# A change to a kernel

A Trainium2 kernel in raw Bass for eight cores. Each change is traced through the code before it is run; then its result is given, and at the end why.

## The inputs

From the reference program:

~~~python
D_MODEL = 1024
BATCH = 1
SEQ = 2048
DEPTH = 1
CHUNK = 64
CONV_WIDTH = 3
D_CONV = D_MODEL
CONV_GROUPS = 16
HEAD_DIM = 64
N_Q_HEADS = 16
N_KV_HEADS = 2
GQA_GROUP = N_Q_HEADS // N_KV_HEADS
D_ATTN = N_Q_HEADS * HEAD_DIM
D_KV = N_KV_HEADS * HEAD_DIM
WINDOW = 128
WINDOW_CHUNKS = WINDOW // CHUNK
RMS_EPS = 1e-6
NEG_INF = -1e30
SPLIT_SIZES = (D_CONV, D_CONV, D_CONV, D_CONV,
               D_ATTN, D_KV, D_KV, D_ATTN,
               D_MODEL, D_MODEL)
SPLIT_POINTS = tuple(int(v) for v in np.cumsum(SPLIT_SIZES)[:-1])
D_IN_PROJ = int(sum(SPLIT_SIZES))
kernel_name = "hybrid_shortconv_swa_sink_gated_merge"
_drawn_inputs = setup_inputs
def setup_inputs(seed: int = 0) -> dict:
    key = jax.random.key(seed)
    ks = jax.random.split(key, 10)
    x = jax.random.normal(ks[0], (BATCH, SEQ, D_MODEL), jnp.float32)
    norm_pre = 1.0 + 0.05 * jax.random.normal(ks[1], (DEPTH, D_MODEL), jnp.float32)
    w_in = jax.random.normal(ks[2], (DEPTH, D_MODEL, D_IN_PROJ), jnp.float32) * D_MODEL ** -0.5
    conv_w = jax.random.normal(ks[3], (DEPTH, CONV_WIDTH, D_CONV), jnp.float32) * CONV_WIDTH ** -0.5
    sinks = 0.5 * jax.random.normal(ks[4], (DEPTH, N_Q_HEADS), jnp.float32)
    w_proj_a = jax.random.normal(ks[5], (DEPTH, D_CONV, D_MODEL), jnp.float32) * D_CONV ** -0.5
    w_proj_b = jax.random.normal(ks[6], (DEPTH, D_ATTN, D_MODEL), jnp.float32) * D_ATTN ** -0.5
    w_out = jax.random.normal(ks[7], (DEPTH, D_MODEL, D_MODEL), jnp.float32) * D_MODEL ** -0.5
    norm_post = 1.0 + 0.05 * jax.random.normal(ks[8], (DEPTH, D_MODEL), jnp.float32)
    return {"x": x, "norm_pre": norm_pre, "w_in": w_in, "conv_w": conv_w, "sinks": sinks,
            "w_proj_a": w_proj_a, "w_proj_b": w_proj_b, "w_out": w_out, "norm_post": norm_post}
def setup_inputs(seed=0):
    import zlib
    import numpy as np
    out = dict(_drawn_inputs(seed))
    spreads = {}
    factors = {'sinks': 8.0}
    for name, (base, spread) in spreads.items():
        noise = np.random.default_rng([zlib.crc32(name.encode()), seed]).standard_normal(out[name].shape)
        drawn = base * np.exp(spread * noise) if base else spread * noise
        out[name] = __import__('jax').numpy.asarray(drawn.astype(out[name].dtype))
    for name, factor in factors.items():
        out[name] = (out[name] * factor).astype(out[name].dtype)
    return out
~~~

## The kernel

This version passes the check below. Parts that the changes do not touch are left out, as marked.

~~~python
from contextlib import ExitStack
import numpy as np
import concourse.bass as bass
from concourse import mybir
CORES = 8
P = 128
D = 1024
KT = D // P
SEQ = 2048
T = SEQ // CORES
NT = T // P
CHUNK = 64
NC = T // CHUNK
HALO = CHUNK
TH = HALO + T
HD = 64
NH = 16
GROUPS = 2
PAIRS = NH // 2
CW = 3
TC = T + CW - 1
SCALE = HD ** -0.5
EPS = 1e-6
NEG = -1e30
WIDE = 512
NWIDE = D // WIDE
PIECE = 1024
RAW, RING = 5, 8
HEAD_JOBS = 6
HEAD_COLS = HEAD_JOBS * P
HEAD_PIECES = KT * HEAD_COLS // PIECE
HEAD_PARTS = [(0, 0, 2 * P), (None, 2 * P, HEAD_COLS)] + [(k, k * HEAD_COLS, (k + 1) * HEAD_COLS) for k in range(1, KT)]
HEAD_AT = [0]
for tile, begin, end in HEAD_PARTS:
    HEAD_AT.append(HEAD_AT[-1] + (tile is not None) * TH + end - begin + (tile == 0) * KT)
HEAD_SPLITS = []
for k in range(KT):
    for begin, end in ((0, 2 * P), (2 * P, HEAD_COLS)) if k < 2 else ((0, HEAD_COLS),):
        HEAD_SPLITS.append((k, begin, end))
SPLIT_PART = [max(n for n, (_, begin, _) in enumerate(HEAD_PARTS) if begin <= k * HEAD_COLS + at) for k, at, _ in HEAD_SPLITS]
SUMS_BESIDE = {HEAD_SPLITS[-4]: (0,), HEAD_SPLITS[-2]: (1,), HEAD_SPLITS[-1]: (2, 3)}
SPLITS_OF = [sum(part <= n for part in SPLIT_PART) for n in range(len(HEAD_PARTS))]
STAGE = 7 * PIECE // 2 + KT
RAW_AT = STAGE + D
GATE_PIECES = (HEAD_PIECES + 1, HEAD_PIECES + 2)
FIRST_RING = HEAD_PIECES + 3
RAW_FIRST = [sum(at < RAW_AT + (slot + 1) * PIECE for at in HEAD_AT[:-1]) * (RAW_AT + slot * PIECE < HEAD_AT[-1])
             for slot in range(RAW)]
WARM = 10
CHANNEL_MAJOR = ("q", "zb", "xa", "c", "za", "b")
CHUNKS = (
    [("kvq", 0)]
    + [(kind, 0) for kind in ("zb", "xa", "c", "za", "b")]
    + [(kind, 1) for kind in ("xa", "c", "za", "b", "q", "zb")]
    + [(kind, c) for c in range(NWIDE) for kind in ("ga", "pa")]
    + [(kind, c) for c in range(NWIDE) for kind in ("gb", "pb")]
)
TOKEN_MAJOR = ("ga", "pa", "gb", "pb")
JOBS, FIRST_JOB, PIECES = [], [], []
for chunk, (kind, at) in enumerate(CHUNKS):
    first = len(PIECES)
    FIRST_JOB.append(len(JOBS))
    if kind == "kvq":
        JOBS += [("v", 0, first, 0), ("k", 0, first, 1)] + [("q", n, first, n) for n in range(4)]
        PIECES += [chunk] * HEAD_PIECES
    elif kind in TOKEN_MAJOR:
        JOBS += [(kind, (at, t), first, t) for t in range(NT)]
        PIECES += [chunk] * 4
    else:
        JOBS += [(kind, at * 4 + n, first, n) for n in range(4)]
        PIECES += [chunk] * 4
FIRST_JOB.append(len(JOBS))
JOB = {(kind, tile): j for j, (kind, tile, _, _) in enumerate(JOBS)}
OUT_PIECE = len(PIECES)
PIECES += [len(CHUNKS)] * 4 + [len(CHUNKS) + 1] * 4
NPIECES = len(PIECES)
BLOCKS = [(HALO + t * P, HALO + (t + 1) * P) for t in range(NT)] + [(0, HALO)]
JOB_BANKS = 4
TURN_BANK, SCORE_BANK, VALUE_BANK = 4, 5, 6
EARLY_BANKS = (0, 1, 2, 3, VALUE_BANK, VALUE_BANK + 1, TURN_BANK, SCORE_BANK)
EARLY = HEAD_JOBS
JOB_BANK = [EARLY_BANKS[j] if j < len(EARLY_BANKS) else (j - EARLY) % JOB_BANKS for j in range(len(JOBS))]
DRAINED_WITH = [j + (kind in CHANNEL_MAJOR and n % 2 == 0) for j, (kind, _, _, n) in enumerate(JOBS)]
RELEASE = [(JOB_BANK[last], sum(DRAINED_WITH[i] == i and JOB_BANK[i] == JOB_BANK[last] for i in range(last + 1)))
           for last in DRAINED_WITH]
SIDE_BY_SIDE = {jobs[0]: jobs for jobs in (range(0, EARLY), range(EARLY, EARLY + 2))}
NORM_JOB, NORM_AFTER = EARLY, EARLY + 2
MEAN_JOB = 4
MEAN_AFTER = EARLY + 1
SQUARES = [(k, k + 1) for k in range(KT)]
ROWS_AT = {28: 0, 36: 1}
DRAINED_BESIDE = {j: [] for j in range(EARLY)}
DRAINED_BESIDE.update((j, [j]) for j in range(EARLY, len(JOBS)))
DRAINED_BESIDE[NORM_JOB] = [0, 1]
SPLIT_BESIDE = {**DRAINED_BESIDE, NORM_JOB: [], 1: [3], 3: [5], 8: [1]}
TURN_V_AFTER = 10
PAIR_STEPS = [tuple(j + n for n in (0, 1, 2, 3, 4, 6, 7)) for j in (13, 20, 28, 35)] + [
    tuple(JOB["q", 4] + n for n in steps) for steps in
    ((2, 3, 4, 5, 6, 8, 9), (5, 6, 7, 8, 8, 10, 11), (8, 9, 10, 11, 11, 12, 13), (10, 11, 12, 13, 13, 14, 15))]
VALUE_STEPS = [tuple(PAIR_STEPS[s][-1] + n for n in steps) for s, steps in ((1, (0, 1, 3)), (3, (0, 1, 3)))] + [
    (PAIR_STEPS[5][-1] + 1, PAIR_STEPS[5][-1] + 2, PAIR_STEPS[5][-1] + 3),
    (PAIR_STEPS[7][-1], PAIR_STEPS[7][-1] + 1, PAIR_STEPS[7][-1] + 2)]
VALUES_BEFORE_SCORES = [sum(values[0] < step[0] for values in VALUE_STEPS) for step in PAIR_STEPS]
SCORES_BEFORE_VALUES = [sum(step[0] <= values[0] for step in PAIR_STEPS) for values in VALUE_STEPS]
SCORES_AFTER, MAX_AT, EXP_AT, SUM_AT, PROBS_AT, TURN_AFTER, TURNED_AT = (
    {j: s for s, j in enumerate(step)} for step in zip(*PAIR_STEPS))
VALUES_AFTER, ATTENDED_AT, UB_AT = ({j: i for i, j in enumerate(step)} for step in zip(*VALUE_STEPS))
GATES = [(kind, tile) for kind, tile, _, n in JOBS if kind in ("za", "zb") and n % 2 == 1]
FIRST_COUNTS = {1: (4, 0, 0, 0, 0, 0), 2: (3, 1, 0, 0)}
HI_COUNTS = {4: (1, 2, 1, 0), 2: (2, 2)}
LO_COUNTS = {4: (0, 2, 1, 1), 2: (1, 3)}
def splits(counts):
    beside = {j: [] for j in range(len(JOBS))}
    for chunk in range(1, len(CHUNKS) + 1):
        pieces = [p for p in range(NPIECES) if PIECES[p] == chunk]
        jobs = range(FIRST_JOB[chunk - 1], FIRST_JOB[chunk])
        for j, n in zip(jobs, FIRST_COUNTS.get(chunk, counts[len(jobs)] if len(jobs) in counts else ())):
            beside[j] += pieces[:n]
            pieces = pieces[n:]
    return beside
HI_BESIDE = splits(HI_COUNTS)
LO_BESIDE = splits(LO_COUNTS)
def build_program():
    nc = bass.Bass("TRN2", target_bir_lowering=False)
    f32, f32r = mybir.dt.float32, mybir.dt.float32r
    ACT, ALU, AX = mybir.ActivationFunctionType, mybir.AluOpType, mybir.AxisListType
    def dram(name, shape, kind="ExternalInput"):
        return nc.dram_tensor(name, shape, f32, kind=kind).ap()
    head = [dram(f"head{n}", [P, HEAD_AT[n + 1] - HEAD_AT[n]]) for n in range(len(HEAD_PARTS))]
    x_own = dram("x_own", [NT, P, D])
    pieces = dram("pieces", [NPIECES - HEAD_PIECES, P, PIECE])
    small = dram("small", [P, CW * KT + PAIRS + 1])
    norm_post = dram("norm_post", [1, D])
    out = dram("out", [NT, P, D], kind="ExternalOutput")
    ctx = ExitStack()
    def sb(name, shape, dt=f32):
        return ctx.enter_context(nc.sbuf_tensor(name, shape, dt))
    def sem(name):
        return ctx.enter_context(nc.semaphore(name))
    early = sb("early", [P, RAW_AT + RAW * PIECE])
    w_raw = early[:, RAW_AT:].rearrange("p (r n) -> p r n", r=RAW)
    w_hi, w_lo = sb("w_hi", [P, RING, PIECE], f32r), sb("w_lo", [P, RING, PIECE], f32r)
    h_hi, h_lo = sb("h_hi", [P, KT, TH], f32r), sb("h_lo", [P, KT, TH], f32r)
    ua_hi, ua_lo = sb("ua_hi", [P, KT, T], f32r), sb("ua_lo", [P, KT, T], f32r)
    m_hi, m_lo = ua_hi, ua_lo
    ub_hi, ub_lo = sb("ub_hi", [P, KT, T], f32r), sb("ub_lo", [P, KT, T], f32r)
    queries = sb("queries", [P, 4, NC, P], f32r)
    keys = sb("keys", [P, GROUPS, 2, TH], f32r)
    v_hi, v_lo = sb("v_hi", [P, NC, P], f32r), sb("v_lo", [P, NC, P], f32r)
    probs = sb("probs", [P, 2, NC, P])
    pt_hi, pt_lo = sb("pt_hi", [P, GROUPS, NC, P], f32r), sb("pt_lo", [P, GROUPS, NC, P], f32r)
    gate_b = sb("gate_b", [P, KT, T])
    gate_raw = gate_b[:, :, :].rearrange("p k n -> p (k n)").rearrange("p (r n) -> p r n", n=PIECE)
    y = gate_b[:, :, :].rearrange("p k n -> p (k n)").rearrange("p (t d) -> p t d", t=NT)
    stage = early[:, 0:STAGE]
    gpre = early[:, 0:KT]
    def xt(k, n=1):
        at = HEAD_AT[[tile for tile, _, _ in HEAD_PARTS].index(k)] + (k == 0) * KT
        return early[:, at:at + n * TH]
    def head_raw(c):
        k, begin, end = HEAD_SPLITS[c]
        n = SPLIT_PART[c]
        at = HEAD_AT[n + 1] - HEAD_PARTS[n][2] + k * HEAD_COLS
        return early[:, at + begin:at + end]
    def head_split(ring, c):
        k, begin, end = HEAD_SPLITS[c]
        return ring[:, 0:HEAD_PIECES, :].rearrange("p r n -> p (r n)")[:, k * HEAD_COLS + begin:k * HEAD_COLS + end]
    v_turned, k_normed = stage[:, 0:TH], stage[:, TH:2 * TH]
    xa_s = stage[:, 0:4 * TC].rearrange("p (k n) -> p k n", k=4)
    cx = stage[:, 4 * TC:8 * TC].rearrange("p (k n) -> p k n", k=4)
    conv = stage[:, 8 * TC:8 * TC + 4 * T].rearrange("p (k n) -> p k n", k=4)
    merged = stage[:, 0:NT * D].rearrange("p (t d) -> p t d", t=NT)
    part_b = stage[:, NT * D:NT * (D + WIDE)].rearrange("p (t n) -> p t n", t=NT)
    gates = sb("gates", [P, 4, T])
    tanh_wide = gates[:, :, :].rearrange("p k n -> p (k n)").rearrange("p (t n) -> p t n", t=NT)
    x_rows = sb("x_rows", [P, NT, D])
    gpost = early[:, STAGE:RAW_AT]
    consts = sb("consts", [P, CW * KT + PAIRS + 1])
    taps = consts[:, 0:CW * KT].rearrange("p (w k) -> p w k", w=CW)
    sink = consts[:, CW * KT:CW * KT + PAIRS]
    halo_mask = consts[:, CW * KT + PAIRS:]
    nsink = sb("nsink", [P, PAIRS])
    mhalf = sb("mhalf", [P, len(BLOCKS)])
    x_ms, x_rstd, half_rstd = (sb(n, [P, len(BLOCKS)]) for n in ("x_ms", "x_rstd", "half_rstd"))
    row_squares = x_rows[:, :, :].rearrange("p t d -> p (t d)")
    last_squares = gates[:, :, :].rearrange("p k n -> p (k n)")
    row_sums = row_squares[:, 0:TH]
    def squares_of(k, n):
        at = row_squares[:, k * TH:(k + n) * TH] if k < KT - 2 else last_squares[:, (k - KT + 2) * TH:(k - KT + 2 + n) * TH]
        return at
    rstd, rstd2 = sb("rstd", [P, TH]), sb("rstd2", [P, TH])
    q_scale, q_nscale, top = (sb(n, [P, NC]) for n in ("q_scale", "q_nscale", "top"))
    ident = sb("ident", [P, P])
    twin = sb("twin", [P, 2, P])
    mx, negm, esum, esink, den, rden = (sb(n, [P, NC]) for n in ("mx", "negm", "esum", "esink", "den", "rden"))
    out_sq = sb("out_sq", [P, NT * NWIDE + 1])
    out_ms, out_rstd = sb("out_ms", [P, NT]), sb("out_rstd", [P, NT])
    bank = ctx.enter_context(nc.psum_tensor("bank", [P, 8, WIDE], f32))
    gate_raw_loaded = [sem(f"gate_raw_loaded{n}") for n in range(len(GATE_PIECES))]
    raw_loaded = [sem(f"raw_loaded{n}") for n in range(RAW)]
    head_hi_ready, head_lo_ready = sem("head_hi_ready"), sem("head_lo_ready")
    head_loaded = [sem(f"head_loaded{n}") for n in range(len(HEAD_PARTS))]
    rows_loaded = [sem(f"rows_loaded{n}") for n in range(NT)]
    consts_loaded, gpost_loaded = map(sem, ("consts_loaded", "gpost_loaded"))
    pool_set, ident_ready, twin_ready, nsink_ready = map(sem, ("pool_set", "ident_ready", "twin_ready", "nsink_ready"))
    xsq_done, sums_added, means_done, xms_ready, xrs_ready, rstd_spread, rstd_ready, rstd2_ready = map(
        sem, ("xsq_done", "sums_added", "means_done", "xms_ready", "xrs_ready", "rstd_spread", "rstd_ready", "rstd2_ready"))
    hhi_ready, hlo_ready = map(sem, ("hhi_ready", "hlo_ready"))
    whi_ready, wlo_ready = sem("whi_ready"), sem("wlo_ready")
    job_done = sem("job_done")
    bank_free = [sem(f"bank_free{n}") for n in range(8)]
    khi_ready, klo_ready, vT_done, vhi_ready, vlo_ready = map(
        sem, ("khi_ready", "klo_ready", "vT_done", "vhi_ready", "vlo_ready"))
    qhi_ready, tanh_ready, gate_ready = map(sem, ("qhi_ready", "tanh_ready", "gate_ready"))
    tap2_done, tap1_done, conv_done, gated_ready, tanh_normed = map(
        sem, ("tap2_done", "tap1_done", "conv_done", "gated_ready", "tanh_normed"))
    uahi_ready, ualo_ready = sem("uahi_ready"), sem("ualo_ready")
    scores_done, low_copied, scores_added, masked, max_ready, top_ready, negm_ready, exp_done = map(
        sem, ("scores_done", "low_copied", "scores_added", "masked", "max_ready", "top_ready", "negm_ready", "exp_done"))
    den_ready, rden_ready, probs_ready, pT_done, pthi_ready, ptlo_ready = map(
        sem, ("den_ready", "rden_ready", "probs_ready", "pT_done", "pthi_ready", "ptlo_ready"))
    values_done, attended, ubhi_ready, ublo_ready = map(sem, ("values_done", "attended", "ubhi_ready", "ublo_ready"))
    msum_ready, mT_done, mhi_ready, mlo_ready = map(sem, ("msum_ready", "mT_done", "mhi_ready", "mlo_ready"))
    rows_done, osq_done, oms_added, ors_ready, y_ready, res_added = map(
        sem, ("rows_done", "osq_done", "oms_added", "ors_ready", "y_ready", "res_added"))
    stored = sem("stored")
    def out_bank(t, begin, end):
        if (t, begin, end) == OUT_PARTS[-1]:
            return bank[:, TURN_BANK, 0:end - begin]
        c = begin // WIDE
        return bank[:, OUT_BANK[t][c], begin - c * WIDE:end - c * WIDE]
    def f(ap):
        return ap.bitcast(f32)
    def raw_slot(p):
        return RAW - 1 if p == HEAD_PIECES else (p - FIRST_RING) % RAW
    def raw_turn(p):
        return sum(raw_slot(o) == raw_slot(p) for o in (HEAD_PIECES, *range(FIRST_RING, p + 1)))
    def raw_of(p):
        return gate_raw[:, GATE_PIECES.index(p), :] if p in GATE_PIECES else w_raw[:, raw_slot(p), :]
    def raw_signal(p):
        if p in GATE_PIECES:
            return gate_raw_loaded[GATE_PIECES.index(p)], 16
        return raw_loaded[raw_slot(p)], 16 * raw_turn(p)
    def wlo_count(p):
        return p + 1 - HEAD_PIECES
    def job_bank(j):
        return bank[:, JOB_BANK[j], :]
    def pair_banks(j, n):
        return bank[:, JOB_BANK[j] - 1:JOB_BANK[j] + 1, TC - n:TC]
    def drained(j):
        return bank_free[RELEASE[j][0]], RELEASE[j][1]
    def frees(j):
        return bank_free[RELEASE[j][0]]
    def twice(ap):
        return ap.unsqueeze(1).to_broadcast([P, 2, ap.shape[1]])
    def piece_tile(ring, first, k, columns, wide=WIDE):
        per = PIECE // wide
        at = k % per * wide
        return ring[:, (first + k // per) % RING, at + columns.start:at + columns.stop]
    OUT_PARTS = [(0, 0, WIDE), (0, WIDE, D), (1, 0, WIDE), (1, WIDE, WIDE + WIDE // 2), (1, WIDE + WIDE // 2, D)]
    STORED_PARTS = [(t, begin, begin + WIDE) for t in range(NT) for begin in range(0, D, WIDE)]
    OUT_BANK = ((VALUE_BANK, VALUE_BANK + 1), (JOB_BANK[-4], JOB_BANK[-3]))
# ... lines 263 to 266 left out
    with ctx, nc.Block() as block:
        @block.sync
        def _(sp):
            def load(p):
                if p in GATE_PIECES:
                    pass
                elif raw_turn(p) == 1 and RAW_FIRST[raw_slot(p)]:
                    sp.wait_ge(head_lo_ready, SPLITS_OF[RAW_FIRST[raw_slot(p)] - 1])
                    sp.wait_ge(xsq_done, RAW_FIRST[raw_slot(p)] - 1)
                elif raw_turn(p) > 1:
                    sp.wait_ge(wlo_ready, wlo_count(p - RAW if p >= FIRST_RING + RAW else HEAD_PIECES))
                sp.dma_start(raw_of(p), pieces[p - HEAD_PIECES]).then_inc(raw_signal(p)[0], 16)
# ... lines 279 to 296 left out
        def _(pe):
            def three(dst, stationary, moving, first, last):
                (s_hi, s_lo), (v_hi_, v_lo_) = stationary, moving
                for n, (s, v) in enumerate(((s_hi, v_hi_), (s_hi, v_lo_), (s_lo, v_hi_))):
                    mm = nc.tensor.matmul(dst, s, v, start=first and n == 0, stop=last and n == 2)
                return mm
            def channel_tile(j, k, tokens):
                first, n = JOBS[j][2:]
                if n == 0 and k % 2 == 0:
                    pe.wait_ge(wlo_ready, wlo_count(first + k // 2))
                cols = slice(n * P, (n + 1) * P)
                return three(job_bank(j)[:, 0:tokens.stop - tokens.start], [piece_tile(w, first, k, cols) for w in (w_hi, w_lo)],
                             [h[:, k, tokens] for h in (h_hi, h_lo)], k == 0, k == KT - 1)
            def channel_job(j, tokens):
                for k in range(KT):
                    mm = channel_tile(j, k, tokens)
                mm.then_inc(job_done, 1)
            def channel_jobs(jobs, tokens):
                for k in range(KT):
                    for j in jobs:
                        mm = channel_tile(j, k, tokens)
                        if k == KT - 1:
                            mm.then_inc(job_done, 1)
            def head_tile(j, k):
                at = k * HEAD_COLS + j * P
                tokens = slice(0 if j < 2 else TH - TC, TH)
                return (job_bank(j)[:, 0:tokens.stop - tokens.start],
                        [w[:, 0:HEAD_PIECES, :].rearrange("p r n -> p (r n)")[:, at:at + P] for w in (w_hi, w_lo)],
                        [h[:, k, tokens] for h in (h_hi, h_lo)])
# ... lines 326 to 340 left out
            def token_job(j, first, t, halves, at):
                for k in range(KT):
                    if t == 0 and k % 2 == 0:
                        pe.wait_ge(wlo_ready, wlo_count(first + k // 2))
                    mm = three(job_bank(j), [u[:, k, at + t * P:at + (t + 1) * P] for u in halves],
                               [piece_tile(w, first, k, slice(0, WIDE)) for w in (w_hi, w_lo)], k == 0, k == KT - 1)
                mm.then_inc(job_done, 1)
            def values_turned():
                pe.wait_ge(*drained(JOB["v", 0]))
                pe.wait_ge(*drained(EARLY + 1))
                for c in range(NC):
                    mm = nc.tensor.transpose(bank[:, TURN_BANK, c * P:(c + 1) * P],
                                             v_turned[:, c * CHUNK:(c + 2) * CHUNK], ident[:, :])
                mm.then_inc(vT_done, 1)
            def scores(s):
                pe.wait_ge(*drained(JOB["q", s]))
                pe.wait_ge(klo_ready, 1)
                if s:
                    pe.wait_ge(scores_added, s)
# ... lines 360 to 368 left out
            def probs_turned(s):
                pe.wait_ge(probs_ready, s + 1)
                if s:
                    pe.wait_ge(ptlo_ready, s)
                else:
                    pe.wait_ge(vlo_ready, 1)
                for c in range(NC):
                    mm = nc.tensor.transpose(bank[:, TURN_BANK, c * P:(c + 1) * P], probs[:, s % 2, c, :], ident[:, :])
                mm.then_inc(pT_done, 1)
            def values(i):
                pe.wait_ge(ptlo_ready, 2 * i + 2)
                if i:
                    pe.wait_ge(attended, i)
                else:
                    for j in range(JOB_BANKS, EARLY):
                        pe.wait_ge(*drained(j))
                pe.wait_ge(scores_added, SCORES_BEFORE_VALUES[i])
                for c in range(NC):
                    mm = three(values_bank[:, c, :, :], [v[:, c, :] for v in (v_hi, v_lo)],
                               [pt[:, :, c, :] for pt in (pt_hi, pt_lo)], True, True)
                mm.then_inc(values_done, 1)
            def merged_turned(c, t):
                n = c * NT + t
                pe.wait_ge(msum_ready, n + 1)
                if n >= 2:
                    pe.wait_ge(mlo_ready, n - 1)
                for k in range(4):
                    at = c * WIDE + k * P
                    mm = nc.tensor.transpose(bank[:, TURN_BANK + n % 2, k * P:(k + 1) * P],
                                             merged[:, t, at:at + P], ident[:, :])
                mm.then_inc(mT_done, 1)
            def row_means():
                pe.wait_ge(sums_added, 4)
                for n, (begin, end) in enumerate(BLOCKS):
                    mm = nc.tensor.matmul(bank[0:end - begin, TURN_BANK, TH + 2 * n:TH + 2 * n + 2], row_sums[:, begin:end],
                                          mhalf[:, 0:2], start=True, stop=True)
                mm.then_inc(means_done, 1)
            def norm_spread():
                pe.wait_ge(xrs_ready, 1)
                pe.wait_ge(*drained(EARLY - 1))
                for n, (begin, end) in enumerate(BLOCKS):
                    mm = nc.tensor.matmul(bank[:, VALUE_BANK, begin:end], x_rstd[:, n:n + 1].to_broadcast([P, P]),
                                          ident[:, 0:end - begin], start=True, stop=True)
                pe.wait_ge(twin_ready, 1)
                for n in range(2):
                    mm = nc.tensor.matmul(bank[:, VALUE_BANK, TH + n:TH + NC:2], twin[:, n, :], x_rstd[:, 0:NT],
                                          start=True, stop=True)
                mm.then_inc(rstd_spread, 1)
# ... lines 417 to 419 left out
            for j, (kind, tile, first, n) in enumerate(JOBS):
# ... lines 421 to 442 left out
                if j == NORM_AFTER:
                    norm_spread()
                if j == TURN_V_AFTER:
                    values_turned()
                if j in TURN_AFTER:
# ... lines 448 to 456 left out
            def out_part(t, begin, end, half):
                c = begin // WIDE
                for k in range(half * 4, half * 4 + 4):
                    p = OUT_PIECE + half * 4 + c * 2 + k % 4 // 2
                    pe.wait_ge(wlo_ready, wlo_count(p))
                    pe.wait_ge(mlo_ready, half * NT + t + 1)
                    at = k % 2 * WIDE - c * WIDE
                    cols = slice(at + begin, at + end)
                    mm = three(out_bank(t, begin, end), [m[:, k, t * P:(t + 1) * P] for m in (m_hi, m_lo)],
                               [w[:, p % RING, cols] for w in (w_hi, w_lo)], k == 0, k == KT - 1)
                return mm
# ... lines 468 to 480 left out
        def _(act):
            A = nc.scalar
            def head_hi(c):
                A.activation(head_split(w_hi, c), head_raw(c), ACT.Copy).then_inc(head_hi_ready, 1)
            def split_hi(p):
                act.wait_ge(*raw_signal(p))
                if p >= RING:
                    act.wait_ge(job_done, FIRST_JOB[PIECES[p - RING] + 1])
                A.activation(w_hi[:, p % RING, :], raw_of(p), ACT.Copy).then_inc(whi_ready, 1)
            def copy_low(s):
                act.wait_ge(scores_done, s + 1)
                if s >= 2:
                    act.wait_ge(pT_done, s - 1)
                A.activation(pair_probs[:, s % 2, :, :, :], scores_banks[:, :, :, 1, :], ACT.Copy).then_inc(low_copied, 1)
            def exponentials(s):
                act.wait_ge(negm_ready, s + 1)
                for c in range(NC):
                    A.activation(probs[:, s % 2, c, :], probs[:, s % 2, c, :], ACT.Exp, bias=negm[:, c:c + 1],
                                 scale=q_scale[:, c:c + 1], accum_out=esum[:, c:c + 1])
                A.activation(esink[:, :], negm[:, :], ACT.Exp, bias=sink[:, s:s + 1]).then_inc(exp_done, 1)
            def probabilities(s):
                act.wait_ge(rden_ready, s + 1)
                for c in range(NC):
                    i_ = A.activation(probs[:, s % 2, c, :], probs[:, s % 2, c, :], ACT.Copy, scale=rden[:, c:c + 1])
                i_.then_inc(probs_ready, 1)
            def probs_hi(s):
                act.wait_ge(pT_done, s + 1)
                if s >= 2:
                    act.wait_ge(values_done, s // 2)
                A.activation(pt_hi[:, s % 2, :, :].rearrange("p c n -> p (c n)"), bank[:, TURN_BANK, :],
                             ACT.Copy).then_inc(pthi_ready, 1)
            def ub_high(i):
                act.wait_ge(attended, i + 1)
                A.activation(ub_hi[:, 2 * i:2 * i + 2, :], gate_b[:, 2 * i:2 * i + 2, :], ACT.Copy,
                             scale=0.5).then_inc(ubhi_ready, 1)
            def merged_hi(c, t):
                n = c * NT + t
                act.wait_ge(mT_done, n + 1)
                A.activation(m_hi[:, c * 4:c * 4 + 4, t * P:(t + 1) * P],
                             bank[:, TURN_BANK + n % 2, :].rearrange("p (k n) -> p k n", n=P), ACT.Copy,
                             scale=0.5).then_inc(mhi_ready, 1)
            def x_squares(n):
                k, end = SQUARES[n]
                A.activation(squares_of(k, end - k), xt(k, end - k), ACT.Square).then_inc(xsq_done, 1)
            def norm_forms():
                A.activation(q_scale[:, :], bank[:, VALUE_BANK, TH:TH + NC], ACT.Copy, scale=SCALE)
                A.activation(q_nscale[:, :], bank[:, VALUE_BANK, TH:TH + NC], ACT.Copy, scale=-SCALE)
                A.activation(half_rstd[:, :], x_rstd[:, :], ACT.Copy, scale=0.5)
                A.activation(rstd2[:, :], bank[:, VALUE_BANK, 0:TH], ACT.Square).then_inc(rstd2_ready, 1)
# ... lines 530 to 580 left out
            for j, (kind, tile, first, n) in enumerate(JOBS):
# ... lines 582 to 587 left out
                if j in UB_AT:
                    ub_high(UB_AT[j])
                if j == TURN_V_AFTER + 1:
                    act.wait_ge(vT_done, 1)
                    A.activation(v_hi[:, :, :].rearrange("p c n -> p (c n)"), bank[:, TURN_BANK, :],
                                 ACT.Copy).then_inc(vhi_ready, 1)
                before, at_before = JOBS[j - 1][0:2]
                ahead = int(before in ("b", "c") and at_before % 2 == 1)
                for p in HI_BESIDE[j][:ahead]:
                    split_hi(p)
                if before == "c" and at_before % 2 == 1:
                    act.wait_ge(*drained(j - 1))
                    if at_before >= 4:
                        act.wait_ge(ualo_ready, (at_before - 4) // 2 + 1)
                    for i in (at_before - 1, at_before):
                        A.activation(conv[:, i % 4, :], cx[:, i % 4, CW - 1:], ACT.Copy,
                                     scale=taps[:, CW - 1, i:i + 1]).then_inc(tap2_done, 1)
                if before == "b" and at_before % 2 == 1:
                    act.wait_ge(*drained(j - 1))
                    A.activation(ua_hi[:, at_before - 1:at_before + 1, :], conv[:, at_before % 4 - 1:at_before % 4 + 1, :],
                                 ACT.Copy, scale=0.5).then_inc(uahi_ready, 1)
                if kind == "pb" and tile == (1, 0):
                    merged_hi(0, 1)
                if kind == "gb" and tile == (1, 0):
                    merged_hi(0, 0)
                for p in HI_BESIDE[j][ahead:]:
                    split_hi(p)
                if j == NORM_JOB:
                    act.wait_ge(rstd_spread, 1)
                    A.activation(rstd[:, :], bank[:, VALUE_BANK, 0:TH], ACT.Copy).then_inc(rstd_ready, 1)
                if j == NORM_JOB + 1:
                    norm_forms()
                if j in PROBS_AT:
                    probabilities(PROBS_AT[j])
                for d in SPLIT_BESIDE[j]:
                    act_part(d, *JOBS[d][0:2])
            for p in range(OUT_PIECE + 4, NPIECES):
                split_hi(p)
                if p == OUT_PIECE + 5:
                    merged_hi(1, 0)
            merged_hi(1, 1)
            for n, (t, begin, end) in enumerate(OUT_PARTS):
                act.wait_ge(rows_done, n + 1)
                A.activation(merged[:, t, begin:end], out_bank(t, begin, end), ACT.Square, scale=D ** -0.5,
                             accum_out=out_sq[:, n:n + 1]).then_inc(osq_done, 1)
        @block.vector
        def _(dve):
            V = nc.vector
            def head_lo(c):
                dve.wait_ge(head_hi_ready, c + 1)
                V.tensor_tensor(head_split(w_lo, c), head_raw(c), f(head_split(w_hi, c)), ALU.subtract).then_inc(head_lo_ready, 1)
            def split_lo(p):
                dve.wait_ge(whi_ready, wlo_count(p))
                V.tensor_tensor(w_lo[:, p % RING, :], raw_of(p), f(w_hi[:, p % RING, :]),
                                ALU.subtract).then_inc(wlo_ready, 1)
            def maxima(s, step):
                if step == 0:
                    dve.wait_ge(low_copied, s + 1)
                    V.tensor_tensor(pair_probs[:, s % 2, :, :, :], scores_banks[:, :, :, 0, :], pair_probs[:, s % 2, :, :, :],
                                    ALU.add).then_inc(scores_added, 1)
                elif step == 1:
                    dve.wait_ge(scores_added, s + 1)
                    V.tensor_scalar(probs[:, s % 2, 0, 0:CHUNK], probs[:, s % 2, 0, 0:CHUNK], halo_mask, None,
                                    ALU.add).then_inc(masked, 1)
                    dve.wait_ge(masked, s + 1)
                    V.tensor_reduce(mx[:, :], probs[:, s % 2, :, :], AX.X, ALU.max).then_inc(max_ready, 1)
                elif step == 2:
                    dve.wait_ge(max_ready, s + 1)
                    V.tensor_tensor(top[:, :], mx[:, :], q_nscale[:, :], ALU.mult).then_inc(top_ready, 1)
                else:
                    dve.wait_ge(nsink_ready, 1)
                    dve.wait_ge(top_ready, s + 1)
                    V.tensor_scalar(negm[:, :], top[:, :], nsink[:, s:s + 1], None, ALU.min).then_inc(negm_ready, 1)
            def sums(s, step):
                if step == 0:
                    dve.wait_ge(exp_done, s + 1)
                    V.tensor_tensor(den[:, :], esum[:, :], esink[:, :], ALU.add).then_inc(den_ready, 1)
                else:
                    dve.wait_ge(den_ready, s + 1)
                    V.reciprocal(rden[:, :], den[:, :]).then_inc(rden_ready, 1)
            def probs_lo(s):
                dve.wait_ge(pthi_ready, s + 1)
                V.tensor_tensor(pt_lo[:, s % 2, :, :].rearrange("p c n -> p (c n)"), bank[:, TURN_BANK, :],
                                f(pt_hi[:, s % 2, :, :]).rearrange("p c n -> p (c n)"), ALU.subtract).then_inc(ptlo_ready, 1)
            def attend(i):
                dve.wait_ge(values_done, i + 1)
                dve.wait_ge(gate_ready, GATES.index(("zb", 2 * i + 1)) + 1)
                for g in range(GROUPS):
                    r = slice(g * HD, (g + 1) * HD)
                    gate = gate_b[r, 2 * i:2 * i + 2, :].rearrange("p a (c n) -> p c a n", n=CHUNK)
                    got = values_bank[r, :, g, :].rearrange("p c (a n) -> p c a n", a=2)
                    i_ = V.tensor_tensor(gate, got, gate, ALU.mult)
                i_.then_inc(attended, 1)
            def ub_low(i):
                dve.wait_ge(ubhi_ready, i + 1)
                V.scalar_tensor_tensor(ub_lo[:, 2 * i:2 * i + 2, :], gate_b[:, 2 * i:2 * i + 2, :], 0.5,
                                       f(ub_hi[:, 2 * i:2 * i + 2, :]), ALU.mult, ALU.subtract).then_inc(ublo_ready, 1)
            def convolve(last):
                for i in (last - 1, last):
                    dve.wait_ge(tap2_done, i + 1)
                    V.scalar_tensor_tensor(conv[:, i % 4, :], cx[:, i % 4, 1:1 + T], taps[:, 1, i:i + 1], conv[:, i % 4, :],
                                           ALU.mult, ALU.add).then_inc(tap1_done, 1)
                for i in (last - 1, last):
                    dve.wait_ge(tap1_done, i + 1)
                    V.scalar_tensor_tensor(conv[:, i % 4, :], cx[:, i % 4, 0:T], taps[:, 0, i:i + 1], conv[:, i % 4, :],
                                           ALU.mult, ALU.add).then_inc(conv_done, 1)
            def ua_low(i):
                dve.wait_ge(uahi_ready, i // 2 + 1)
                V.scalar_tensor_tensor(ua_lo[:, i - 1:i + 1, :], conv[:, i % 4 - 1:i % 4 + 1, :], 0.5,
                                       f(ua_hi[:, i - 1:i + 1, :]), ALU.mult, ALU.subtract).then_inc(ualo_ready, 1)
            def merged_lo(c, t):
                n = c * NT + t
                dve.wait_ge(mhi_ready, n + 1)
                V.scalar_tensor_tensor(m_lo[:, c * 4:c * 4 + 4, t * P:(t + 1) * P],
                                       bank[:, TURN_BANK + n % 2, :].rearrange("p (k n) -> p k n", n=P), 0.5,
                                       f(m_hi[:, c * 4:c * 4 + 4, t * P:(t + 1) * P]), ALU.mult,
                                       ALU.subtract).then_inc(mlo_ready, 1)
            def x_mean():
                dve.wait_ge(means_done, 1)
                means = bank[:, TURN_BANK, TH:TH + 2 * len(BLOCKS)].rearrange("p (n w) -> p n w", w=2)[:, :, 0]
                V.tensor_scalar(x_ms[:, 0:NT], means[:, 0:NT], -2.0 / D, EPS, ALU.mult, ALU.add).then_inc(xms_ready, 1)
                V.tensor_scalar(x_ms[0:HALO, NT:], means[0:HALO, NT:], -2.0 / D, EPS, ALU.mult, ALU.add).then_inc(xms_ready, 1)
            def sum_squares(step):
                tiles = (4, 6, 8, 8)[step]
                dve.wait_ge(xsq_done, [end for _, end in SQUARES].index(tiles) + 1)
                if step:
                    dve.wait_ge(sums_added, step)
                pair, half = row_squares[:, 0:2 * TH], row_squares[:, TH:2 * TH]
                if step < 3:
                    V.tensor_tensor(pair, pair, squares_of(tiles - 2, 2), ALU.add).then_inc(sums_added, 1)
                else:
                    V.tensor_tensor(row_sums, row_sums, half, ALU.add).then_inc(sums_added, 1)
            def first_part(j, kind, tile):
                if kind in ("q", "ga", "gb") or DRAINED_WITH[j] != j:
                    return
                n = JOBS[j][3]
                pair = slice(n - 1, n + 1)
                dve.wait_ge(job_done, j + 1)
                if kind == "v":
                    dve.wait_ge(rstd_ready, 1)
                    V.tensor_tensor(v_turned[:, :], job_bank(j)[:, 0:TH], rstd[:, :], ALU.mult).then_inc(frees(j), 1)
                elif kind == "k":
                    V.tensor_tensor(k_normed[:, :], job_bank(j)[:, 0:TH], rstd[:, :], ALU.mult).then_inc(frees(j), 1)
                elif kind in ("zb", "za"):
                    before = [gate for gate, _ in GATES[:GATES.index((kind, tile))]]
                    if before and before[-1] == "za":
                        dve.wait_ge(gated_ready, before.count("za"))
                    elif before:
                        dve.wait_ge(gate_ready, len(before))
                    V.tensor_tensor(gates[:, 2:4, :], pair_banks(j, T), twice(rstd[:, HALO:]), ALU.mult).then_inc(frees(j), 1)
                elif kind == "xa":
                    dve.wait_ge(rstd2_ready, 1)
                    V.tensor_tensor(xa_s[:, pair, :], pair_banks(j, TC), twice(rstd2[:, TH - TC:]), ALU.mult).then_inc(frees(j), 1)
                elif kind == "c":
                    dve.wait_ge(*drained(JOB["xa", tile]))
                    V.tensor_tensor(cx[:, pair, :], pair_banks(j, TC), xa_s[:, pair, :], ALU.mult).then_inc(frees(j), 1)
                elif kind == "b":
                    dve.wait_ge(gated_ready, tile // 2 + 1)
                    V.tensor_tensor(conv[:, pair, :], pair_banks(j, T), conv[:, pair, :], ALU.mult).then_inc(frees(j), 1)
                else:
                    c, t = tile
                    cols = slice(c * WIDE, (c + 1) * WIDE)
                    if kind == "pa":
                        dve.wait_ge(tanh_normed, c * NT + t + 1)
                        V.scalar_tensor_tensor(merged[:, t, cols], tanh_wide[:, t, :], x_rstd[:, t:t + 1], job_bank(j),
                                               ALU.add, ALU.mult).then_inc(frees(j), 1)
                    else:
                        dve.wait_ge(*drained(JOB["gb", tile]))
                        V.scalar_tensor_tensor(part_b[:, t, :], tanh_wide[:, t, :], 1.0, job_bank(j),
                                               ALU.add, ALU.mult).then_inc(frees(j), 1)
                        dve.wait_ge(*drained(j))
                        V.tensor_tensor(merged[:, t, cols], merged[:, t, cols], part_b[:, t, :],
                                        ALU.add).then_inc(msum_ready, 1)
            def second_part(j, kind, tile):
                if DRAINED_WITH[j] != j:
                    return
                if kind == "k":
                    dve.wait_ge(khi_ready, 1)
                    for g in range(GROUPS):
                        r = slice(g * HD, (g + 1) * HD)
                        for half in range(2):
                            i_ = V.tensor_tensor(keys[half * HD:(half + 1) * HD, g, 1, :], k_normed[r, :],
                                                 f(keys[r, g, 0, :]), ALU.subtract)
                    i_.then_inc(klo_ready, 1)
                elif kind == "q":
                    q = pair_banks(j, T).rearrange("p b (c n) -> p b c n", n=CHUNK)
                    for a in range(2):
                        r, cols = slice(a * HD, (a + 1) * HD), slice(a * CHUNK, (a + 1) * CHUNK)
                        pair = slice(tile % 4 - 1, tile % 4 + 1)
                        dve.wait_ge(qhi_ready, tile // 2 * 2 + a + 1)
                        i_ = V.tensor_tensor(queries[(1 - a) * HD:(2 - a) * HD, pair, :, cols], q[r],
                                             f(queries[r, pair, :, cols]), ALU.subtract)
                    i_.then_inc(frees(j), 1)
                elif kind in ("zb", "za"):
                    dve.wait_ge(tanh_ready, GATES.index((kind, tile)) + 1)
                    V.scalar_tensor_tensor(gate_b[:, tile - 1:tile + 1, :] if kind == "zb" else gates[:, 2:4, :], gates[:, 0:2, :],
                                           1.0, gates[:, 2:4, :], ALU.add, ALU.mult).then_inc(gate_ready, 1)
                elif kind == "c":
                    convolve(tile)
            def third_part(j, kind, tile):
                if kind != "za" or tile % 2 == 0:
                    return
                dve.wait_ge(gate_ready, GATES.index((kind, tile)) + 1)
                dve.wait_ge(conv_done, tile + 1)
                pair = slice(tile % 4 - 1, tile % 4 + 1)
                V.tensor_tensor(conv[:, pair, :], conv[:, pair, :], gates[:, 2:4, :], ALU.mult).then_inc(gated_ready, 1)
            for c, (k, begin, _) in enumerate(HEAD_SPLITS):
                if begin == 0:
                    dve.wait_ge(hhi_ready, k + 1)
                    V.scalar_tensor_tensor(h_lo[:, k, :], xt(k), gpre[:, k:k + 1], f(h_hi[:, k, :]), ALU.mult,
                                           ALU.subtract).then_inc(hlo_ready, 1)
                head_lo(c)
                if HEAD_SPLITS[c] in SUMS_BESIDE:
                    for step in SUMS_BESIDE[HEAD_SPLITS[c]]:
                        sum_squares(step)
            dve.wait_ge(consts_loaded, 16)
            V.tensor_scalar(nsink[:, :], sink, -1.0, None, ALU.mult).then_inc(nsink_ready, 1)
            for j, (kind, tile, first, n) in enumerate(JOBS):
                if j == MEAN_JOB:
                    x_mean()
                if j in MAX_AT:
                    maxima(MAX_AT[j], 0)
                if j in SUM_AT:
                    sums(SUM_AT[j], 0)
                before = SPLIT_BESIDE.get(j - 1, [])
                for d in before:
                    if JOBS[d][0] == "q":
                        second_part(d, *JOBS[d][0:2])
                if j in UB_AT:
                    ub_low(UB_AT[j])
                for p in LO_BESIDE[j][:1]:
                    split_lo(p)
                if j in SUM_AT:
                    sums(SUM_AT[j], 1)
                if j in MAX_AT:
                    maxima(MAX_AT[j], 1)
                if j in TURNED_AT and kind in CHANNEL_MAJOR:
                    probs_lo(TURNED_AT[j])
                for p in LO_BESIDE[j][1:]:
                    split_lo(p)
                if j in TURNED_AT and kind in TOKEN_MAJOR:
                    probs_lo(TURNED_AT[j])
                if j in ATTENDED_AT:
                    attend(ATTENDED_AT[j])
                if j > 1 and JOBS[j - 2][0] == "b" and JOBS[j - 2][1] % 2 == 1:
                    ua_low(JOBS[j - 2][1])
                if kind == "pb" and tile == (1, 0):
                    merged_lo(0, 0)
                for d in before:
                    if JOBS[d][0] != "q":
                        second_part(d, *JOBS[d][0:2])
                if j in MAX_AT:
                    maxima(MAX_AT[j], 2)
                for d in before:
                    third_part(d, *JOBS[d][0:2])
                if j in MAX_AT:
                    maxima(MAX_AT[j], 3)
                for d in DRAINED_BESIDE[j]:
                    first_part(d, *JOBS[d][0:2])
                if j == TURN_V_AFTER + 5:
                    dve.wait_ge(vhi_ready, 1)
                    V.tensor_tensor(v_lo[:, :, :].rearrange("p c n -> p (c n)"), bank[:, TURN_BANK, :],
                                    f(v_hi[:, :, :]).rearrange("p c n -> p (c n)"), ALU.subtract).then_inc(vlo_ready, 1)
                if kind == "pb" and tile == (1, 0):
                    merged_lo(0, 1)
            for p in range(OUT_PIECE + 4, NPIECES):
                split_lo(p)
                if p == OUT_PIECE + 5:
                    merged_lo(1, 0)
                if p == OUT_PIECE + 6:
                    merged_lo(1, 1)
            dve.wait_ge(gpost_loaded, 16)
            for n, (t, begin, end) in enumerate(OUT_PARTS):
                first = [part[0] for part in OUT_PARTS].index(t)
                last = n + 1 == len(OUT_PARTS) or OUT_PARTS[n + 1][0] != t
                dve.wait_ge(osq_done, n + 1)
                if n == first + 1:
                    V.tensor_scalar(out_ms[:, t:t + 1], out_sq[:, first:n], out_sq[:, n:n + 1], EPS, ALU.add,
                                    ALU.add).then_inc(oms_added, 1)
                elif n > first:
                    dve.wait_ge(oms_added, n - t - 1)
                    V.tensor_tensor(out_ms[:, t:t + 1], out_ms[:, t:t + 1], out_sq[:, n:n + 1], ALU.add).then_inc(oms_added, 1)
                V.tensor_tensor(y[:, t, begin:end], out_bank(t, begin, end), gpost[:, begin:end], ALU.mult).then_inc(y_ready, 1)
                if last:
                    dve.wait_ge(ors_ready, t + 1)
                    dve.wait_ge(rows_loaded[t], 16)
                    dve.wait_ge(y_ready, n + 1)
                    for t_, begin, end in STORED_PARTS:
                        if t_ == t:
                            V.scalar_tensor_tensor(x_rows[:, t, begin:end], y[:, t, begin:end], out_rstd[:, t:t + 1],
                                                   x_rows[:, t, begin:end], ALU.mult, ALU.add).then_inc(res_added, 1)
        @block.gpsimd
        def _(pool):
            G = nc.gpsimd
            G.memset(x_ms[:, :], 1.0).then_inc(pool_set, 1)
            G.memset(mhalf[:, :], -0.5).then_inc(pool_set, 1)
            G.memset(ident[:, :], 0.0).then_inc(pool_set, 1)
            pool.wait_ge(pool_set, 3)
            G.affine_select(out=ident[:, :], in_=ident[:, :], compare_op=ALU.not_equal, fill=1.0, base=0,
                            pattern=[[-1, P]], channel_multiplier=1).then_inc(ident_ready, 1)
            pool.wait_ge(ident_ready, 1)
            G.tensor_copy(twin[:, :, :].rearrange("p r (a n) -> p r a n", a=2),
                          ident[:, :].rearrange("p (r n) -> p r n", r=2).unsqueeze(2).to_broadcast([P, 2, 2, CHUNK])
                          ).then_inc(twin_ready, 1)
            pool.wait_ge(xms_ready, 2)
            G.tensor_tensor(x_rstd[:, :], x_ms[:, :], mhalf[:, :], ALU.pow).then_inc(xrs_ready, 1)
            for t in range(NT):
                pool.wait_ge(oms_added, sum(part[0] <= t for part in OUT_PARTS) - t - 1)
                G.tensor_tensor(out_rstd[:, t:t + 1], out_ms[:, t:t + 1], mhalf[:, 0:1], ALU.pow).then_inc(ors_ready, 1)
    return nc
def lay_out(inputs):
    a = {name: np.asarray(value, dtype=np.float32) for name, value in inputs.items()}
    w_in = a["w_in"][0]
    widths = (D, D, D, D, D, GROUPS * HD, GROUPS * HD, D, D, D)
    starts = np.cumsum((0,) + widths)
    xa, b, c, za, q, k, v, zb, ga, gb = (w_in[:, s:s + n] for s, n in zip(starts, widths))
    q = q.reshape(D, GROUPS, PAIRS // 2, 2 * HD).transpose(0, 2, 1, 3).reshape(D, D)
    zb = zb.reshape(D, GROUPS, NH // GROUPS, HD).transpose(0, 2, 1, 3).reshape(D, D)
    pb = a["w_proj_b"][0].reshape(GROUPS, NH // GROUPS, HD, D).transpose(1, 0, 2, 3).reshape(D, D)
    by_kind = {"q": q, "zb": zb, "xa": xa, "c": c, "za": za, "b": b, "ga": ga, "gb": gb,
               "pa": a["w_proj_a"][0], "pb": pb, "out": a["w_out"][0]}
    def cut(w):
        per = PIECE // w.shape[1]
        return list(w.reshape(-1, per, P, w.shape[1]).transpose(0, 2, 1, 3).reshape(-1, P, PIECE))
    laid = []
    for kind, at in CHUNKS:
        if kind != "kvq":
            laid += cut(by_kind[kind][:, at * WIDE:(at + 1) * WIDE])
    for half in range(2):
        for at in range(NWIDE):
            laid += cut(by_kind["out"][half * WIDE:(half + 1) * WIDE, at * WIDE:(at + 1) * WIDE])
    pieces = np.ascontiguousarray(np.stack(laid))
    kvq = np.concatenate([v, k, q[:, 0:4 * P]], axis=1).reshape(KT, P, HEAD_COLS).transpose(1, 0, 2).reshape(P, KT * HEAD_COLS)
    def by_partition(vector):
        return vector.reshape(-1, P).T
    heads = a["sinks"][0].reshape(GROUPS, PAIRS // 2, 2).transpose(1, 0, 2).reshape(PAIRS, 2)
    vectors = [by_partition(a["conv_w"][0, w]) for w in range(CW)]
    vectors.append(np.repeat(heads.T, CHUNK, axis=0))
    x = a["x"].reshape(SEQ, D)
    padded = np.concatenate([np.zeros((HALO, D), np.float32), x])
    maps = []
    for core in range(CORES):
        mask = np.full((P, 1), NEG if core == 0 else 0.0, np.float32)
        own = padded[core * T:core * T + TH].T.reshape(KT, P, TH).transpose(1, 0, 2)
        head = [np.concatenate(([] if k is None else [own[:, k]]) + [kvq[:, begin:end]], axis=1)
                for k, begin, end in HEAD_PARTS]
        head[0] = np.concatenate([by_partition(a["norm_pre"][0]), head[0]], axis=1)
        maps.append({
            **{f"head{n}": np.ascontiguousarray(part) for n, part in enumerate(head)},
            "x_own": np.ascontiguousarray(x[core * T:(core + 1) * T].reshape(NT, P, D)),
            "pieces": pieces,
            "small": np.ascontiguousarray(np.concatenate(vectors + [mask], axis=1)),
            "norm_post": np.ascontiguousarray(a["norm_post"]),
        })
    return maps
def kernel(x, norm_pre, w_in, conv_w, sinks, w_proj_a, w_proj_b, w_out, norm_post):
    from concourse.bass_utils import run_bass_kernel_spmd
    maps = lay_out({"x": x, "norm_pre": norm_pre, "w_in": w_in, "conv_w": conv_w, "sinks": sinks,
                    "w_proj_a": w_proj_a, "w_proj_b": w_proj_b, "w_out": w_out, "norm_post": norm_post})
    res = run_bass_kernel_spmd(build_program(), maps, core_ids=list(range(CORES)))
    return np.concatenate([res.results[core]["out"].reshape(T, D) for core in range(CORES)]).reshape(1, SEQ, D)
~~~

## The check

Each version is built for the chip and then run in the instruction-level simulator with its race detector on. The run must end, and the outputs must be finite and agree with the reference within bounds. A version can fail by a data race, a semaphore race, a deadlock, NaN or inf, wrong values, a read of memory that it has not written, or a refusal by the build. The simulator fills memory that was never written with NaN and refuses most reads of bytes that still belong to an earlier tile.

## Change 1, to the kernel above

~~~diff
--- before.py
+++ after.py
@@ -92,7 +92,7 @@
 DRAINED_BESIDE = {j: [] for j in range(EARLY)}
 DRAINED_BESIDE.update((j, [j]) for j in range(EARLY, len(JOBS)))
 DRAINED_BESIDE[NORM_JOB] = [0, 1]
-SPLIT_BESIDE = {**DRAINED_BESIDE, NORM_JOB: [], 1: [3], 3: [5], 8: [1]}
+SPLIT_BESIDE = {**DRAINED_BESIDE, NORM_JOB: [], 1: [3], 3: [5], 8: [], 9: [1, 9]}
 TURN_V_AFTER = 10
 PAIR_STEPS = [tuple(j + n for n in (0, 1, 2, 3, 4, 6, 7)) for j in (13, 20, 28, 35)] + [
     tuple(JOB["q", 4] + n for n in steps) for steps in
@@ -737,6 +737,7 @@
                     V.tensor_tensor(gates[:, 2:4, :], pair_banks(j, T), twice(rstd[:, HALO:]), ALU.mult).then_inc(frees(j), 1)
                 elif kind == "xa":
                     dve.wait_ge(rstd2_ready, 1)
+                    dve.wait_ge(klo_ready, 1)
                     V.tensor_tensor(xa_s[:, pair, :], pair_banks(j, TC), twice(rstd2[:, TH - TC:]), ALU.mult).then_inc(frees(j), 1)
                 elif kind == "c":
                     dve.wait_ge(*drained(JOB["xa", tile]))
@@ -844,7 +845,7 @@
                     maxima(MAX_AT[j], 3)
                 for d in DRAINED_BESIDE[j]:
                     first_part(d, *JOBS[d][0:2])
-                if j == TURN_V_AFTER + 5:
+                if j == TURN_V_AFTER + 7:
                     dve.wait_ge(vhi_ready, 1)
                     V.tensor_tensor(v_lo[:, :, :].rearrange("p c n -> p (c n)"), bank[:, TURN_BANK, :],
                                     f(v_hi[:, :, :]).rearrange("p c n -> p (c n)"), ALU.subtract).then_inc(vlo_ready, 1)
~~~

### Trace

1. The diff.
- Hunk 1: `SPLIT_BESIDE` becomes `8: [], 9: [1, 9]`. The second treatment of job 1 (k) moves one job later on ScalarE (`act_part`) and VectorE (`second_part`). It touches `keys`, `k_normed`, `khi_ready` and `klo_ready`.
- Hunk 2: the xa branch of `first_part` gains `dve.wait_ge(klo_ready, 1)` before it writes `xa_s`.
- Hunk 3: the `v_lo` subtraction moves from j == 15 to j == 17. It touches `TURN_BANK` (4), `v_hi`, `v_lo`, `vhi_ready` and `vlo_ready`.

2. Job numbers: v 0, k 1, q 2 to 5, zb 6 to 9, xa 10 to 13, c 14 to 17, za 18 to 21. The old dictionary had 9: [9] from `DRAINED_BESIDE`; the new one keeps job 9 in its list, so its tanh and gate work is still done. Job 8 has n = 2 and `DRAINED_WITH` 9. `second_part` returns at once for it, and the pair is handled under 9. Whether `act_part(8)` would do anything is hidden, but the old list for 8 was [1] and did not contain 8 either.

3. VectorE uses `before = SPLIT_BESIDE.get(j - 1, [])`. At j = 9 it is now empty; at j = 10 it is [1, 9]. The k part waits `khi_ready` 1, subtracts four times and increments `klo_ready` to 1. Then job 9 waits `tanh_ready` 2. ScalarE at j = 9 issues `act_part(1)` and then `act_part(9)`. Both engines keep the same order, k before zb.

4. Could this be a cycle? `act_part` is left out. Its k input `k_normed` was written at VectorE j = 6, where `DRAINED_BESIDE[6] = [0, 1]`. The job 9 input comes from `first_part(9)` at VectorE j = 9, which waits `job_done` 10 and `gate_ready` 1. That gate comes from `second_part(7)` at j = 8. None of these waits needs `khi_ready` or `klo_ready`, so ScalarE gets through j = 9 and VectorE gets through j = 10.

5. Does the later read of `k_normed` meet an overwrite? `k_normed` is stage columns 320 to 640. `xa_s` with TC = 258 covers 0 to 516 for its first pair and 516 to 1032 for its second. The first write is at j = 11, since job 10 returns (`DRAINED_WITH` 11). VectorE has by then waited `khi_ready` at j = 10, which covers the ScalarE read. The added `klo_ready` wait covers VectorE's own last read; the Trainium skill's PSUM page calls the VectorE queue strict FIFO, so the three earlier subtractions precede it.

6. Could the added wait block? The increment is issued at j = 10 on the same queue, ahead of the wait at j = 11. At jobs 13, 27 and 29 the semaphore already stands at 1. It has one increment, so no other increment can meet the wait.

7. `v_turned` (columns 0 to 320) is also overwritten at j = 11. The transposes follow job 10 on TensorE, and `first_part(11)` waits `job_done` 12. Matmuls complete in program order, so those reads are done. This is unchanged.

8. First consumer of the low keys: `scores(0)` after job 13 waits `klo_ready` 1. VectorE at j = 10 needs nothing from TensorE past job 9. The delayed increment arrives without a cycle. The middle of `scores` is left out, but this wait is printed.

9. Hunk 3: who may touch bank 4 between jobs 15 and 17? `PAIR_STEPS[0]` is (13, 14, 15, 16, 17, 19, 20). Jobs from 8 on use banks 0 to 3. The next printed writer is `probs_turned(0)` after job 19, which waits `vlo_ready` 1. `scores_banks` is defined in left-out lines. The next scores after pair 0 come at job 20, behind that same wait, while `scores(0)` at 13 could already precede the old read at 15. The move therefore opens no new overlap with scores.

10. At j = 17 VectorE runs `first_part(17)` behind `job_done` 18, then waits `vhi_ready` 1, given by ScalarE at j = 11. TensorE reaches job 19 before needing `vlo_ready`; VectorE needs only job 17. No cycle forms.

11. Consumers of `v_lo`: `values(0)`, after job 27, follows `probs_turned(0)` on the same TensorE queue, so the write is already observed. `v_hi` has one printed writer. VectorE's neighbours at j = 15 to 17 work on `xa_s`, `cx`, sums and weight splits, none of which uses v.

12. Operands are unchanged: the v subtraction takes one PSUM input, and the key subtraction takes two SBUF inputs on the same partitions `r`. No space is added.

13. Weighing: the riskiest access is the xa write over `k_normed` at j = 11, only one iteration after its last reads. `khi_ready` and the new `klo_ready` wait close it. The later bank 4 read is closed by `vlo_ready` before `probs_turned(0)`. The residual doubt is the unseen `act_part`. The forecast is a pass.

Verdict before the run: it passes the check (chance of passing: 93 in 100).

### Result

The version passed the check. It also gave the right result on a Trainium2 chip.

## Why change 1 passed

A near version failed with a data race:

~~~text
RaceCondition: Single-core race (core 0)
WRITE(early) without proper synchronization with prior op READ(early) which is DVE instruction #44, but this WRITE is only synchronized with DVE instructions through #42.
Prior Instruction I-3085 : DVE TensorTensor out=[dt.float32r@keys_set+82240:[[1280, 64], [1, 320]]] in=[dt.float32@early_set+320:[[9736, 64], [1, 320]], dt.float32@keys_set:[[1280, 64], [1, 320]]] op=AluOpType.subtract 
Current Instruction I-3096 : DVE TensorTensor out=[dt.float32@early_set:[[9736, 128], [1, 516]]] in=[dt.float32@bank_set:[[4096, 128], [512, 2], [1, 258]], dt.float32@rstd2_set+62:[[320, 128], [0, 2], [1, 258]]] op=AluOpType.mult  update:S[bank_free1]++1
~~~

From that version to this one:

~~~diff
--- before.py
+++ after.py
@@ -738,4 +738,5 @@
                 elif kind == "xa":
                     dve.wait_ge(rstd2_ready, 1)
+                    dve.wait_ge(klo_ready, 1)
                     V.tensor_tensor(xa_s[:, pair, :], pair_banks(j, TC), twice(rstd2[:, TH - TC:]), ALU.mult).then_inc(frees(j), 1)
                 elif kind == "c":
~~~

The place most easily broken is the first xa write. `xa_s[:, pair, :]` covers columns 0 to 516 of `early`, and `k_normed` is columns 320 to 640, so columns 320 to 515 are shared. Hunk 1 puts the four key subtractions at VectorE's j = 10, one iteration before that write at j = 11. The added `dve.wait_ge(klo_ready, 1)` waits for the increment on the last subtraction.

The near version lacks only this line. Its message names a key subtraction reading `early_set+320` (I-3085, DVE #44) and the 516-column write (I-3096), which was synchronised only through #42. The printed waits between them, such as `job_done` 12 and `rstd2_ready`, do not cover the subtractions.

In the starting kernel the subtractions stood at j = 9, before `first_part(9)`. Likely `act_part(9)` waited for that drain before its tanh, so VectorE's `tanh_ready` wait at j = 10 covered them; `act_part` is not printed.

The rule comes from the message: the detector wants a wait or an explicit drain between a compute instruction's read and a later overwrite, even on one engine. The moved `v_lo` subtraction stays ahead of the next printed bank 4 writer through `dve`'s `vlo_ready`, which `probs_turned(0)` awaits.

The trace in hindsight. The forecast was right, and step 5 decided it: it found the overlap of `k_normed` with the first `xa_s` pair and closed it with the added wait. Step 11's list of neighbours leaves out the `conv` updates of `convolve(1)` at VectorE's j = 16, which do not touch v either. The near version's message confirms that this is the live risk. Step 5's cover of the ScalarE read by `khi_ready` and step 4's absence of a cycle rested partly on the left-out `act_part`; steps 8 and 9 on the left-out parts of `scores` and of the `scores_banks` definition. The pass settles those doubts for the simulator run, and the chip run gave right values. The trace did not say what protected the pair in the starting kernel.

To carry over. When a read is moved later on an engine, check whether the waits that used to cover it before its buffer is overwritten, even on the same engine, still rest on an increment of that engine that follows it, and whether an added wait covers the last such read.
